# A change to a kernel

A Trainium2 kernel in Tile. Each change is traced through the code before it is run; then its result is given, and at the end why.

## The inputs

From the reference program:

~~~python
D_MODEL = 1024
BATCH = 1
SEQ = 1024
DEPTH = 2
DEC_BATCH = 8
DEC_SEQ = 8
PAST_LEN = 8192
PAGE_SIZE = 128
N_EVEN = (DEPTH + 1) // 2
N_ODD = DEPTH // 2
D_A = D_MODEL
CONV_W = 31
H_B = 8
DK_B = 128
DV_B = 128
D_B = H_B * DV_B
CHUNK_B = 64
D_C = 2 * D_MODEL
H_C = 8
DG_C = D_C // H_C
CHUNK_C = 128
EPS = 1e-6
HK_B = H_B * DK_B
D_IN_AB = 3 * D_A + 2 * HK_B + 2 * D_B
SPLIT_AB = [D_A, 2 * D_A, 3 * D_A, 3 * D_A + HK_B, 3 * D_A + 2 * HK_B, 3 * D_A + 2 * HK_B + D_B]
kernel_name = 'hybrid_conformerconv_hgrn2_gmlp_decode_step'
_first_inputs = setup_inputs
_narrow_inputs = setup_inputs
~~~

The reference program's inputs, by name, type and shape:

~~~text
x_prompt: float32 [1, 1024, 1024]
x_sample: float32 [8, 8, 1024]
state_conv: float32 [1, 8, 30, 1024]
state_hgrn: float32 [1, 8, 8, 128, 128]
norm_ab: float32 [1, 1024]
w_in_ab: float32 [1, 1024, 7168]
conv_w: float32 [1, 31, 1024]
conv_b: float32 [1, 1024]
ln_a_g: float32 [1, 1024]
ln_a_b: float32 [1, 1024]
lb_logits: float32 [2, 1024]
onorm_b: float32 [1, 8, 128]
w_out_ab: float32 [1, 2048, 1024]
norm_c: float32 [1, 1024]
w_in_c: float32 [1, 1024, 6144]
ln_c_g: float32 [1, 2048]
ln_c_b: float32 [1, 2048]
w_s: float32 [1, 8, 128, 128]
b_s: float32 [1, 8, 128]
w_out_c: float32 [1, 2048, 1024]
final_norm: float32 [1024]
~~~

## The kernel

This version passes the check below. Parts that the changes do not touch are left out, as marked.

~~~python
from collections import deque
from contextlib import ExitStack
import concourse.bass as bass
import concourse.tile as tile
from concourse import mybir
from concourse.masks import make_identity
from concourse._compat import with_exitstack
F32 = mybir.dt.float32
F32R = mybir.dt.float32r
I32 = mybir.dt.int32
AF = mybir.ActivationFunctionType
ALU = mybir.AluOpType
P = 128
D = 1024
NPR = 1024
NSB = 8
NSS = 8
NS = NSB * NSS
T = NPR + NS
KD = D // P
PIECES = ((0, 364), (364, 362), (726, 362))
FIRST = ((0, 256), (256, 416), (672, 416))
CW = 31
EPS = 1e-6
NFT = 31
AHEAD = 2
LAG = 1
PACE = 1.06
OUT_GAPS = (2, 3, 2, 4, 3, 3, 3, 3)
# ... lines 30 to 38 left out
):
    nc = tc.nc
    cst = ctx.enter_context(tc.tile_pool(name="cst", bufs=1))
    ftp = ctx.enter_context(tc.tile_pool(name="ftp", bufs=NFT))
    wrp = ctx.enter_context(tc.tile_pool(name="wrp", bufs=2))
    whp = ctx.enter_context(tc.tile_pool(name="whp", bufs=3))
    smp = ctx.enter_context(tc.tile_pool(name="smp", bufs=2))
    mmp = ctx.enter_context(tc.tile_pool(name="mmp", bufs=4, space=bass.MemoryType.PSUM))
    axp = ctx.enter_context(tc.tile_pool(name="axp", bufs=4, space=bass.MemoryType.PSUM))
    def ft(name, dt=F32, shape=(P, T)):
        return ftp.tile(list(shape), dt, tag="ft", name=name)
    def ta(name, shape, dt=F32):
        return smp.tile(list(shape), dt, tag="a", bufs=5, name=name)
    def tb(name, shape, dt=F32):
        return smp.tile(list(shape), dt, tag="b", bufs=10, name=name)
    def th(name, shape, dt=F32):
        return smp.tile(list(shape), dt, tag="h", bufs=6, name=name)
    def ps_mm(name):
        return mmp.tile([P, 512], F32, tag="mm", name=name)
    def ps_ax(name):
        return axp.tile([P, 512], F32, tag="ax", name=name)
    def dscr(name, n, w=T, p=P):
        return [tc.dram_tile([p, w], F32, name=f"{name}{i}") for i in range(n)]
# ... lines 62 to 65 left out
    def counted(f):
        def g(**kw):
            n = 1
            for d_ in kw["out"].shape[1:]:
                n *= d_
            clk["dve"] += 0.13 + n / 960
            return f(**kw)
        return g
# ... lines 74 to 80 left out
    mm = nc.tensor.matmul
# ... lines 82 to 85 left out
    def rows(t):
        return P if t < 8 else NS
    ident = cst.tile([P, P], F32, name="ident")
    make_identity(nc, ident)
    epsc = cst.tile([P, 1], F32, name="epsc")
    nc.vector.memset(epsc, EPS)
    warm = cst.tile([P, 1], F32, name="warm")
# ... lines 93 to 95 left out
    def split(hi, lo, src):
        act(out=hi, in_=src, func=AF.Copy)
        tt_op(out=lo, in0=src, in1=hi.bitcast(F32), op=ALU.subtract)
    def wload(spec):
        kind, w2d, rws, c0 = spec
        shape = {"u": [P, 8, P], "h": [P, 4, 256], "q": [P, 2, 512]}[kind]
        nk, nc_ = shape[1:]
        raw = wrp.tile(shape, F32, tag="wr", name="wr")
        load(out=raw, in_=w2d[rws * P:(rws + nk) * P, c0:c0 + nc_].rearrange("(k p) c -> p k c", p=P))
        return raw, shape
    def wsplit(rw, final=False):
        raw, shape = rw
        if not final:
            hi = whp.tile(shape, F32R, tag="wh", name="wh")
            lo = whp.tile(shape, F32R, tag="wl", name="wl")
        else:
            hi, lo = ft("fwh", F32R, shape), ft("fwl", F32R, shape)
        split(hi, lo, raw)
        return hi, lo
    VAL, GLU, AGT, QC, FC, IC, BGT = (1024 * i for i in range(7))
    wspecs = []
    def plan_u(w2d, c0):
        wspecs.append(("u", w2d, 0, c0))
    def plan_h(w2d, c0, r0=0, n=2):
        for q in range(n):
            wspecs.append(("h", w2d, r0 + 4 * q, c0))
    order0 = [("glu", 0, 0), ("glu", 1, 0), ("val", 0, 1), ("val", 1, 1)]
    for h in range(8):
# ... lines 124 to 154 left out
    def pump():
        if len(wraw) < 2 and wspecs:
            wraw.append((wload(wspecs.popleft()), clk["tick"]))
        if wraw and len(wready) + wuse[0] < 3 and clk["tick"] - wraw[0][1] >= 2:
            wready.append(wsplit(wraw.popleft()[0]))
    def prefetch(n):
        while len(wready) < n and (wraw or wspecs):
            wready.append(wsplit(wraw.popleft()[0] if wraw else wload(wspecs.popleft())))
    def wget(n=1, ahead=None):
        prefetch(n if here["manual"] else n + AHEAD)
        wuse[0] = n
        return [wready.popleft() for _ in range(n)]
    hand = ExitStack()
    hand.enter_context(tc.manual_schedule())
    here = {"manual": True, "exp": 0, "pre": False, "last": False, "kind": "glu"}
    wfirst = []
    gr = tb("gr", [8, P])
# ... lines 172 to 180 left out
    nab = cst.tile([P, 8], F32, name="nab")
# ... lines 182 to 184 left out
    def rsqrt_cols(dst, src, scale):
        tsc(out=dst, in0=src, scalar1=scale, scalar2=EPS, op0=ALU.mult, op1=ALU.add)
        act(out=dst, in_=dst, func=AF.Sqrt)
        nc.vector.reciprocal(out=dst, in_=dst)
    ss0 = cst.tile([P, 9], F32, name="ss0")
# ... lines 190 to 194 left out
    def squares(grp):
        for t in grp:
            n = rows(t)
            sc_ = ss0[0:n, t:t + 1]
            if t % 2 == 1:
                stt(out=junk[0][0:n, 0:D], in0=xt[t][0:n, :], scalar=1.0, in1=xt[t][0:n, :],
                    op0=ALU.mult, op1=ALU.mult, accum_out=sc_)
            else:
                act(out=junk[1][0:n, 0:D], in_=xt[t][0:n, :], func=AF.Square, accum_out=sc_)
# ... lines 204 to 217 left out
    def turned(grp, ks):
        c0 = grp[0] * P
        cn = sum(rows(t) for t in grp)
        for k in ks:
            pst = ps_ax("pst")
            for t in grp:
                n = rows(t)
                o = (t - grp[0]) * P
                if t < 4:
                    mm(pst[:, o:o + n], xt[t][:, k * P:(k + 1) * P], dg[t], start=True, stop=True)
                else:
                    nc.tensor.transpose(pst[:, o:o + n], xt[t][0:n, k * P:(k + 1) * P], ident[0:n, 0:n])
            hi = xh[k][:, c0:c0 + cn]
            act(out=hi, in_=pst[:, 0:cn], func=AF.Copy, scale=nab[:, k:k + 1])
            stt(out=xl[k][:, c0:c0 + cn], in0=pst[:, 0:cn], scalar=nab[:, k:k + 1], in1=hi.bitcast(F32),
                op0=ALU.mult, op1=ALU.subtract)
    early = {}
    sigs = {}
    def begun(i, j):
        c0, cn = FIRST[j]
        ps = ps_mm("ps")
        wh, wl = wfirst[i]
        for k in range(KD):
            mm(ps[:, 0:cn], wh[:, k, :], xh[k][:, c0:c0 + cn], start=(k == 0), stop=False)
            mm(ps[:, 0:cn], wh[:, k, :], xl[k][:, c0:c0 + cn], start=False, stop=False)
            mm(ps[:, 0:cn], wl[:, k, :], xh[k][:, c0:c0 + cn], start=False, stop=(k == KD - 1))
        early[i, j] = ps
    def gated_first(i, j):
        c0, cn = FIRST[j]
        act(out=sigs[i][:, c0:c0 + cn], in_=early.pop((i, j))[:, 0:cn], func=AF.Sigmoid)
    squares(groups[0])
    scales(groups[0])
# ... lines 250 to 275 left out
    oner = cst.tile([P, P], F32R, name="oner")
# ... lines 277 to 280 left out
    def select(t, pattern, base, cm):
        nc.gpsimd.affine_select(out=t, in_=t, pattern=pattern, compare_op=ALU.is_ge,
                                fill=0.0, base=base, channel_multiplier=cm)
# ... lines 284 to 286 left out
    mcaus = cst.tile([P, P], I32, name="mcaus")
    bmf = cst.tile([NS, NSB], F32, name="bmf")
# ... lines 289 to 291 left out
    bm4 = cst.tile([96, 4], F32, name="bm4")
# ... lines 293 to 296 left out
    msamp = cst.tile([NS, NS], I32, name="msamp")
    mblk = cst.tile([NS, NSB], I32, name="mblk")
    scm = cst.tile([P, 512 + NS], F32, name="scm")
# ... lines 300 to 302 left out
    repl = cst.tile([NSS, NSB, NSS], F32, name="repl")
    sct = []
    for g in range(2):
        t = cst.tile([P, 4, P], F32, name=f"sct{g}")
        nc.gpsimd.memset(t, 0.0)
        sct.append(t)
    scts = cst.tile([NS, NS], F32, name="scts")
    nc.gpsimd.memset(scts, 0.0)
    wsb = cst.tile([NS, NSB, NSS], F32, name="wsb")
# ... lines 312 to 324 left out
    prm = cst.tile([P, nrow], F32, name="prm")
    cwt = cst.tile([P, CW, KD], F32, name="cwt")
# ... lines 327 to 330 left out
    lbt = cst.tile([P, 4, KD], F32, name="lbt")
    tail = ft("tail", F32R, (P, KD, P))
    def col(o, i):
        return prm[:, o + i:o + i + 1]
# ... lines 335 to 368 left out
    def lbc(r, h):
        return lbt[:, r, h:h + 1]
    gens, pend = [], deque()
    bg = deque()
    def step():
        for g in list(gens):
            try:
                next(g)
            except StopIteration:
                gens.remove(g)
    def slot(ev, us, steps=True):
        while pend:
            pend.popleft()()
# ... lines 382 to 393 left out
    def unit_w(wks, ah, al, evac, pieces=PIECES, every=1):
        n_k = len(wks)
        for j, (c0, cn) in enumerate(pieces):
            ps = ps_mm("ps")
            cs = slice(c0, c0 + cn)
            for k, (wh, wl) in enumerate(wks):
                mm(ps[:, 0:cn], wh, ah[k][:, cs], start=(k == 0), stop=False)
                mm(ps[:, 0:cn], wh, al[k][:, cs], start=False, stop=False)
                mm(ps[:, 0:cn], wl, ah[k][:, cs], start=False, stop=(k == n_k - 1))
            if here["manual"]:
                here["pre"] = here["last"] and j == len(pieces) - 3
                slot(lambda c0=c0, cn=cn, ps=ps: evac(c0, cn, ps[:, 0:cn]), 3 * n_k * cn / 2400, j % every == 0)
            else:
                evac(c0, cn, ps[:, 0:cn])
    def unit(ah, al, evac, pieces=PIECES):
        (wh, wl), = wget()
        unit_w([(wh[:, k, :], wl[:, k, :]) for k in range(KD)], ah, al, evac, pieces)
    def tails(ah, al):
        t = ft("tail", F32R, (P, KD, P))
        for k in range(KD):
            nc.vector.tensor_copy(out=t[:, k, 0:NS], in_=ah[k][:, NPR:T].bitcast(F32))
            nc.vector.tensor_copy(out=t[:, k, NS:P], in_=al[k][:, NPR:T].bitcast(F32))
        return t
    def token_unit(ah, al, tail, evac):
        ws = wget(2)
        def w(k):
            return ws[k // 4][0][:, k % 4, :], ws[k // 4][1][:, k % 4, :]
        def done(ev, us):
            if here["manual"]:
                here["pre"] = False
                slot(ev, us)
            else:
                ev()
        for t in range(8):
            ps = ps_mm("ps")
            ts = slice(t * P, (t + 1) * P)
            for k in range(KD):
                wh, wl = w(k)
                mm(ps[:, 0:256], ah[k][:, ts], wh, start=(k == 0), stop=False)
                mm(ps[:, 0:256], ah[k][:, ts], wl, start=False, stop=False)
                mm(ps[:, 0:256], al[k][:, ts], wh, start=False, stop=(k == KD - 1))
            done(lambda t=t, ps=ps: evac(t, P, ps[:, 0:256]), 2.56)
        ps = ps_mm("ps")
        for k in range(KD):
            wh, wl = w(k)
            if k > 0:
                mm(ps[0:NS, 0:256], tail[:, k - 1, 0:NS], w(k - 1)[1], start=False, stop=False)
            if k == KD - 1:
                mm(ps[0:NS, 0:256], tail[:, k, 0:NS], wl, start=False, stop=False)
            mm(ps[:, 0:256], tail[:, k, :], wh, start=(k == 0), stop=(k == KD - 1))
        def last():
            tl = ta("tl", [NS, 256])
            act(out=tl, in_=ps[NS:P, 0:256], func=AF.Copy)
            tt_op(out=tl, in0=ps[0:NS, 0:256], in1=tl, op=ALU.add)
            return tl
        def tail_out(tl):
            evac(8, NS, tl)
            yield
        if here["manual"]:
            done(lambda: gens.append(tail_out(last())), 1.7)
        else:
            evac(8, NS, last())
    def act_evac(dst, func):
        return lambda a, n, ps: act(out=dst[:, a:a + n], in_=ps, func=func)
    def reload(src, name, dt=F32):
        t = ft(name, dt)
        load(out=t if dt == F32 else t.bitcast(F32), in_=src)
        return t
    y_d = dscr("y_d", KD)
    ag_d = dscr("ag_d", KD)
    bh_d = dscr("bh_d", KD)
    bl_d = dscr("bl_d", KD)
    stc = state_conv[0].rearrange("b r d -> (b r) d")
    SW = CW - 1 + NSS
    sts, hd, vrows = {}, {}, {}
    ln_a = {}
    heads_done = set()
    gens.append(params())
    def keep(dst, src):
        store(out=dst, in_=src)
        yield
    def conv(i, ab, ab_s):
        y = ft(f"y{i}")
        yp = y[:, 0:NPR]
        ysv = y[:, NPR:T].rearrange("p (b s) -> p b s", s=NSS)
        for j in range(CW):
            w = cwt[:, j, i:i + 1]
            if j == 0:
                tsc(out=yp, in0=ab[:, 0:NPR], scalar1=w, scalar2=col(o_cb, i), op0=ALU.mult, op1=ALU.add)
                tsc(out=ysv, in0=ab_s[:, :, 0:NSS], scalar1=w, scalar2=col(o_cb, i), op0=ALU.mult, op1=ALU.add)
            else:
                stt(out=yp, in0=ab[:, j:j + NPR], scalar=w, in1=yp, op0=ALU.mult, op1=ALU.add)
                stt(out=ysv, in0=ab_s[:, :, j:j + NSS], scalar=w, in1=ysv, op0=ALU.mult, op1=ALU.add)
            yield
        if i == 0:
            ln_a["sy"] = y
        else:
            tt_op(out=ln_a["sy"], in0=ln_a["sy"], in1=y, op=ALU.add)
        gens.append(keep(y_d[i], y))
        if i == KD - 1:
            gens.append(norm_a())
    def u_glu(i):
        if i >= 2:
            sigs[i] = ft("sg")
        for q in range(2):
            st = smp.tile([120, P], F32, tag="st", bufs=4, name="st")
            load(out=st, in_=stc[q * 120:(q + 1) * 120, i * P:(i + 1) * P])
            sts[i, q] = st
        if i < 2:
            gated_first(i, 1)
            begun(i, 2)
            wget()
            wuse[0] = 0
            slot(lambda: gated_first(i, 2), 4.2)
        else:
            unit(xh, xl, act_evac(sigs[i], AF.Sigmoid))
    def u_val(i):
        sg = sigs.pop(i)
        cc = slice(i * P, (i + 1) * P)
        ab = ft("ab")
        ab_s = smp.tile([P, NSB, SW], F32, tag="abs", bufs=3, name="abs")
        def pre():
            pst = ps_ax("pst")
            for q in range(2):
                nc.tensor.transpose(pst[:, q * 120:(q + 1) * 120], sts.pop((i, q)), ident[0:120, 0:120])
            nc.vector.memset(ab[:, 0:CW - 1], 0.0)
            yield
            act(out=ab_s[:, :, 0:CW - 1], in_=pst[:, 0:240].rearrange("p (b r) -> p b r", r=CW - 1), func=AF.Copy)
        def evac(a, n, ps):
            pn = min(a + n, NPR) - a
            tt_op(out=ab[:, CW - 1 + a:CW - 1 + a + pn], in0=ps[:, 0:pn], in1=sg[:, a:a + pn], op=ALU.mult)
            if pn < n:
                tt_op(out=ab_s[:, :, CW - 1:], in0=ps[:, pn:n].rearrange("p (b s) -> p b s", s=NSS),
                      in1=sg[:, NPR:T].rearrange("p (b s) -> p b s", s=NSS), op=ALU.mult)
        def post():
            bg.append(conv(i, ab, ab_s))
            ct = tb("ct", [P, NSB, NSS])
            act(out=ct, in_=ab_s[:, :, CW - 1:], func=AF.Copy)
            yield
            pst = ps_ax("pst")
            nc.tensor.transpose(pst[0:CW - 1, 0:P], ab[:, NPR:NPR + CW - 1], ident)
            nc.tensor.transpose(pst[0:NS, P:2 * P], ct.rearrange("p b s -> p (b s)"), ident)
            yield
            cv = ta("cv", [CW - 1, P])
            act(out=cv, in_=pst[0:CW - 1, 0:P], func=AF.Copy)
            cs = ta("cs", [NS, P])
            act(out=cs, in_=pst[0:NS, P:2 * P], func=AF.Copy)
            store(out=conv_prompt[0, 0, :, cc], in_=cv)
            store(out=conv_sample[0, :, CW - 1 - NSS:, cc], in_=cs)
        gens.append(pre())
        if i == 0:
            for j in range(3):
                c0, cn = FIRST[j]
                if j > 0:
                    begun(2, j)
                if j == 2:
                    wget()
                    wuse[0] = 0
                ev = lambda c0=c0, cn=cn, ps=early[2, j]: evac(c0, cn, ps[:, 0:cn])
                if j == 0:
                    pend.append(ev)
                else:
                    slot(ev, 4.2)
        else:
            unit(xh, xl, evac)
        gens.append(post())
    def chunks(t2):
        return ((t2[:, 0:NPR].rearrange("p (c s) -> p c s", s=64), 32, 16, 0),
                (t2[:, NPR:T].rearrange("p (c s) -> p c s", s=NSS), 4, 8, 16))
    def u_f(h):
        kk = ft("kk")
        hd[h] = {"k2": kk, "done": 0}
        def post():
            while not here["exp"]:
                yield
            bc = ft("bc")
            act(out=bc, in_=kk, func=AF.Ln, scale=lbc(1, h), bias=lbc(0, h))
            act(out=kk, in_=kk, func=AF.Identity, scale=lbc(2, h), bias=lbc(1, h))
            yield
            for a, n, m in ((0, 512, scm[:, 0:512]), (512, 512, scm[:, 0:512]), (NPR, NS, scm[:, 512:])):
                vscan(out=bc[:, a:a + n], data0=m, data1=bc[:, a:a + n],
                      initial=0.0, op0=ALU.mult, op1=ALU.add)
            e2 = ft("e2")
            for (bv, mid, cn, o), (ev, _, _, _) in zip(chunks(bc), chunks(e2)):
                tt_op(out=ev, in0=bv, in1=bv[:, :, mid:mid + 1].to_broadcast(list(bv.shape)), op=ALU.subtract)
            yield
            sm = smp.tile([P, 4, 24], F32, tag="sm", bufs=4, name="sm")
            for (bv, mid, cn, o), (ev, _, _, _) in zip(chunks(bc), chunks(e2)):
                for r, src, at in ((0, bv, mid), (1, ev, ev.shape[2] - 1), (2, bv, bv.shape[2] - 1)):
                    act(out=sm[:, r, o:o + cn], in_=src[:, :, at:at + 1].rearrange("p c o -> p (c o)"), func=AF.Exp)
            act(out=bc, in_=e2, func=AF.Exp)
            hd[h].update(e1=bc, sm=sm)
            act(out=e2, in_=e2, func=AF.Exp, scale=-1.0)
            yield
            tt_op(out=kk, in0=kk, in1=e2, op=ALU.mult)
            dc = sm[:, 2, 0:16].rearrange("p (b c) -> p b c", c=2)
            tt_op(out=sm[:, 3, 0:8], in0=dc[:, :, 0], in1=dc[:, :, 1], op=ALU.mult)
        unit(xh, xl, act_evac(kk, AF.Sigmoid))
        gens.append(post())
    def u_i(p):
        vr = {}
        vrows[p] = vr
        def evac(t, n, ps):
            if t == 8:
                vr[8] = ta("vs", [NS, 256])
            else:
                if t % 4 == 0:
                    vr["w"] = ft("va", F32, (P, 4, 256))
                vr[t] = vr["w"][:, t % 4, :]
            act(out=vr[t], in_=ps, func=AF.Silu)
        token_unit(xh, xl, tail, evac)
    def u_q(h):
        q2 = ft("q2")
        hd[h]["q2"] = q2
        def evac(a, n, ps):
            tt_op(out=q2[:, a:a + n], in0=ps, in1=hd[h]["e1"][:, a:a + n], op=ALU.mult)
        unit(xh, xl, evac)
        hd[h]["o"] = ft("o")
        gens.extend([states(h, 0), states(h, 1), decode(h)])
    def states(h, g):
        d = hd[h]
        k2, q2, sm, vr, o_t = d["k2"], d["q2"], d["sm"], vrows[h // 2], d["o"]
        hs = slice((h % 2) * P, (h % 2) * P + P)
        gs = slice(g * 512, (g + 1) * 512)
        for _ in range(g * LAG):
            yield
        q4, k3 = th("q4", [P, 8, 64]), th("k3", [P, 8, 64])
        for dst, src, r in ((k3, k2, 1), (q4, q2, 0)):
            tt_op(out=dst, in0=src[:, gs].rearrange("p (c s) -> p c s", s=64),
                  in1=sm[:, r, 8 * g:8 * g + 8, None].to_broadcast([P, 8, 64]), op=ALU.mult)
        for _ in range(LAG):
            yield
        sc = ps_ax("sc")
        for b in range(4):
            cs = slice((4 * g + b) * P, (4 * g + b + 1) * P)
            mm(sc[:, b * P:(b + 1) * P], k2[:, cs], q2[:, cs], start=True, stop=True)
            mm(sc[0:64, b * P + 64:(b + 1) * P], k3[:, 2 * b, :], q4[:, 2 * b + 1, :], start=True, stop=True)
        yield
        vpred(out=sct[g], mask=mcaus[:, None, :].to_broadcast([P, 4, P]),
              data=sc.rearrange("p (b t) -> p b t", b=4))
        for b in range(4):
            act(out=k3[:, 2 * b, :], in_=k3[:, 2 * b, :], func=AF.Copy, scale=sm[:, 2, 8 * g + 2 * b + 1:8 * g + 2 * b + 2])
        kp = ps_ax("kp")
        for b in range(4):
            nc.tensor.transpose(kp[:, b * P:(b + 1) * P],
                                k3[:, 2 * b:2 * b + 2, :].rearrange("p c s -> p (c s)"), ident)
        yield
        kt = th("kt", [P, 512])
        act(out=kt, in_=kp, func=AF.Copy)
        dp = ps_ax("dp")
        for b in range(4):
            mm(dp[:, b * P:(b + 1) * P], kt[:, b * P:(b + 1) * P], vr[4 * g + b][:, hs], start=True, stop=True)
        for b in range(4):
            act(out=q4[:, 2 * b + 1, :], in_=q4[:, 2 * b + 1, :], func=AF.Copy,
                scale=sm[:, 2, 8 * g + 2 * b:8 * g + 2 * b + 1])
        yield
        s_in = []
        for b in range(4):
            s_p = d.get("s")
            s_in.append(s_p)
            s_n = tb("Sn", [P, P])
            dpb = dp[:, b * P:(b + 1) * P]
            if s_p is None:
                vcopy(out=s_n, in_=dpb)
            else:
                stt(out=s_n, in0=s_p, scalar=sm[:, 3, 4 * g + b:4 * g + b + 1], in1=dpb,
                    op0=ALU.mult, op1=ALU.add)
            d["s"] = s_n
        op = ps_ax("op")
        for b in range(4):
            bs = slice(b * P, (b + 1) * P)
            mm(op[:, bs], vr[4 * g + b][:, hs], sct[g][:, b, :], start=True, stop=s_in[b] is None)
            if s_in[b] is not None:
                mm(op[:, bs], s_in[b], q4[:, 2 * b:2 * b + 2, :].rearrange("p c s -> p (c s)"),
                   start=False, stop=True)
        yield
        act(out=o_t[:, g * 512:(g + 1) * 512], in_=op, func=AF.Copy)
        if g == 1:
            store(out=hgrn_prompt[0, 0, h], in_=d["s"])
        d["done"] += 1
    def decode(h):
        d = hd[h]
        k2, q2, sm, o_t = d["k2"], d["q2"], d["sm"], d["o"]
        hs = slice((h % 2) * P, (h % 2) * P + P)
        for _ in range(LAG):
            yield
        s0 = ft("s0", F32, (P, NSB, P))
        load(out=s0, in_=state_hgrn[0, :, h].rearrange("b d v -> d b v"))
        vs = vrows[h // 2][8]
        k3s, q4s = tb("k3s", [P, NS]), tb("q4s", [P, NS])
        for dst, src, r in ((k3s, k2, 1), (q4s, q2, 0)):
            tt_op(out=dst.rearrange("p (b s) -> p b s", s=NSS), in0=src[:, NPR:T].rearrange("p (b s) -> p b s", s=NSS),
                  in1=sm[:, r, 16:24, None].to_broadcast([P, NSB, NSS]), op=ALU.mult)
        sc = ps_ax("sc")
        mm(sc[0:NS, 0:NS], k2[:, NPR:T], q2[:, NPR:T], start=True, stop=True)
        v3s = []
        for q in range(2):
            rs = slice(32 * q, 32 * q + 32)
            v3 = tb("v3", [96, P], F32R)
            act(out=v3[0:32, :], in_=vs[rs, hs], func=AF.Copy)
            act(out=v3[32:64, :], in_=vs[rs, hs], func=AF.Copy)
            v3s.append(v3)
        yield
        vpred(out=scts, mask=msamp, data=sc[0:NS, 0:NS])
        ks = ta("ks", [P, 2, 3, 32], F32R)
        k3q = k3s.rearrange("p (q r) -> p q r", q=2)
        act(out=ks[:, :, 0, :], in_=k3q, func=AF.Copy)
        act(out=ks[:, :, 2, :], in_=k3q, func=AF.Copy)
        for q in range(2):
            rs = slice(32 * q, 32 * q + 32)
            tt_op(out=v3s[q][64:96, :], in0=vs[rs, hs], in1=v3s[q][rs, :].bitcast(F32), op=ALU.subtract)
        yield
        tt_op(out=ks[:, :, 1, :], in0=k3q, in1=ks[:, :, 0, :].bitcast(F32), op=ALU.subtract)
        ksf = ks.rearrange("p q a r -> p q (a r)").bitcast(F32)
        kp = ps_ax("kp")
        for q in range(2):
            nc.tensor.transpose(kp[0:96, q * P:(q + 1) * P], ksf[:, q, :], ident)
        vms = []
        for q in range(2):
            vm = th("vm", [96, 4, P], F32R)
            for b in range(4):
                act(out=vm[:, b, :], in_=v3s[q].bitcast(F32), func=AF.Copy, scale=bm4[:, b:b + 1])
            vms.append(vm)
        yield
        kts = ta("kts", [96, 2, P], F32R)
        act(out=kts.rearrange("p q d -> p (q d)"), in_=kp[0:96, 0:2 * P], func=AF.Copy)
        op = ps_ax("op")
        mm(op[:, 0:NS], vs[:, hs], scts, start=True, stop=False)
        for b in range(NSB):
            mm(op[:, b * NSS:(b + 1) * NSS], s0[:, b, :], q4s[:, b * NSS:(b + 1) * NSS], start=False, stop=(b == NSB - 1))
        dps = [ps_ax("dp0"), ps_ax("dp1")]
        for q in range(2):
            mm(dps[q], kts[:, q, :], vms[q].rearrange("p b v -> p (b v)"), start=True, stop=True)
        yield
        act(out=o_t[:, NPR:T], in_=op[:, 0:NS], func=AF.Copy)
        for b in range(NSB):
            stt(out=s0[:, b, :], in0=s0[:, b, :], scalar=sm[:, 2, 16 + b:17 + b],
                in1=dps[b // 4][:, (b % 4) * P:(b % 4 + 1) * P], op0=ALU.mult, op1=ALU.add)
        d["done"] += 1
        yield
        store(out=hgrn_sample[0, :, h].rearrange("b d v -> d b v"), in_=s0)
    def u_bg(h):
        gt = ft("gt")
        unit(xh, xl, act_evac(gt, AF.Silu))
        gens.append(norm_b(h, gt))
    def norm_b(h, gt):
        d = hd[h]
        while d["done"] < 3 or not (here["pre"] or h >= 6):
            yield
        o_t = d["o"]
        sq = ft("sq")
        act(out=sq, in_=o_t, func=AF.Square)
        sh = ft("sh", F32R)
        act(out=sh, in_=sq, func=AF.Copy)
        yield
        sl = ft("sl", F32R)
        tt_op(out=sl, in0=sq, in1=sh.bitcast(F32), op=ALU.subtract)
        yield
        mps = []
        for a, n in PIECES:
            mp = ps_ax("mp")
            mm(mp[:, 0:n], oner, sh[:, a:a + n], start=True, stop=False)
            mm(mp[:, 0:n], oner, sl[:, a:a + n], start=False, stop=True)
            mps.append(mp)
        yield
        for (a, n), mp in zip(PIECES, mps):
            act(out=sq[:, a:a + n], in_=mp[:, 0:n], func=AF.Ln, scale=1.0 / P, bias=epsc)
        yield
        yield
        act(out=sq, in_=sq, func=AF.Exp, scale=-0.5)
        yield
        stt(out=o_t, in0=o_t, scalar=col(o_on, h), in1=sq, op0=ALU.mult, op1=ALU.mult)
        tt_op(out=gt, in0=gt, in1=o_t, op=ALU.mult)
        yield
        bh, bl = ft("bh", F32R), ft("bl", F32R)
        act(out=bh, in_=gt, func=AF.Copy)
        yield
        tt_op(out=bl, in0=gt, in1=bh.bitcast(F32), op=ALU.subtract)
        store(out=bh_d[h], in_=bh.bitcast(F32))
        yield
        store(out=bl_d[h], in_=bl.bitcast(F32))
        heads_done.add(h)
    def u_ag(i):
        agt = ft("agt")
        def evac(a, n, ps):
            act(out=agt[:, a:a + n], in_=ps, func=AF.Silu)
            if a + n == T:
                store(out=ag_d[i], in_=agt)
        unit(xh, xl, evac)
    yrs, ags = {}, {}
    ah, al = [], []
    ln_ok = []
    def y_ahead(i, ag=False):
        if i < KD:
            yrs[i] = reload(y_d[i], "yr")
            if ag:
                ags[i] = reload(ag_d[i], "agr")
    def sums(s, fin):
        mps = []
        for a, n in PIECES[0:2]:
            mps.append(ps_ax("mp"))
            mm(mps[-1][:, 0:n], one1, s[:, a:a + n], start=True, stop=True)
        yield
        for j, (a, n) in enumerate(PIECES):
            fin(a, n, mps[j])
            if j == 0:
                a, n = PIECES[2]
                mps.append(ps_ax("mp"))
                mm(mps[-1][:, 0:n], one1, s[:, a:a + n], start=True, stop=True)
            if j == 1:
                yield
    def norm_a():
        yield
        mean = ft("mean")
        yield from sums(ln_a.pop("sy"), lambda a, n, mp: act(out=mean[:, a:a + n], in_=mp[:, 0:n], func=AF.Copy, scale=1.0 / D))
        yield
        while not ln_ok:
            yield
        y_ahead(0)
        ys, sqs = {}, {}
        for r in range(KD + 2):
            if 4 <= r < KD:
                yield
            if r < KD:
                y_ahead(r + 1)
                ys[r] = yrs.pop(r)
                tt_op(out=ys[r], in0=ys[r], in1=mean, op=ALU.subtract)
            if 1 <= r <= KD:
                sqs[r - 1] = ft("sq")
                act(out=sqs[r - 1], in_=ys.pop(r - 1), func=AF.Square)
            if r >= 3:
                tt_op(out=sqs[0], in0=sqs[0], in1=sqs.pop(r - 2), op=ALU.add)
            yield
        rs = ft("rs")
        def fin(a, n, mp):
            act(out=rs[:, a:a + n], in_=mp[:, 0:n], func=AF.Ln, scale=1.0 / D, bias=epsc)
        y_ahead(0, True)
        yield from sums(sqs.pop(0), fin)
        act(out=rs, in_=rs, func=AF.Exp, scale=-0.5)
# ... lines 833 to 835 left out
        for r in range(KD):
            gens.append(gated(r, yrs.pop(r), ags.pop(r), mean, rs))
            yield
            y_ahead(r + 1, True)
            for _ in range(OUT_GAPS[r] - 1):
                yield
# ... lines 842 to 857 left out
    def resid_load(m):
        xr = ft("xr", F32, (P, 8, P))
        load(out=xr, in_=xp2[:, m * P:(m + 1) * P].rearrange("(t p) c -> p t c", p=P))
        xrs = smp.tile([NS, P], F32, tag="st", bufs=4, name="xrs")
        load(out=xrs, in_=xs2[:, m * P:(m + 1) * P])
        xrl[m] = xr, xrs
# ... lines 864 to 868 left out
        def turn(t0, n):
            pst = ps_ax("pst")
            for o in range(0, n, P):
                r = min(P, n)
                src = xr[:, (t0 + o) // P, :] if n > NS else xrs
                nc.tensor.transpose(pst[:, o:o + r], src, ident[0:r, 0:r])
            psts.append(pst)
        def out(j):
            t0, n = cuts[j]
            act(out=x1[m][:, t0:t0 + n], in_=psts[j][:, 0:n], func=AF.Copy)
# ... lines 879 to 888 left out
    def reload_b(j, to):
        to[0].append(reload(bh_d[j], "oh", F32R))
        to[1].append(reload(bl_d[j], "ol", F32R))
# ... lines 892 to 897 left out
            def reloads():
                for j in range(4):
                    reload_b(j, bhl)
                    if j in (1, 2):
                        yield
# ... lines 903 to 907 left out
    def accum(xs):
        def evac(m):
            xm = xs[m]
            return lambda a, n, ps: tt_op(out=xm[:, a:a + n], in0=ps, in1=xm[:, a:a + n], op=ALU.add)
        return evac
    def out_part(ah, al, evac, ahead=None):
        for mg in range(4):
            (wh, wl), = wget()
            for s in range(2):
                m = 2 * mg + s
                if ahead is not None:
                    ahead(m)
                ms = slice(s * P, (s + 1) * P)
                unit_w([(wh[:, k, ms], wl[:, k, ms]) for k in range(4)], ah, al, evac(m), every=2)
    nxt = {}
    def fetch(ks, hd_, ld_):
        nxt[ks[0]] = ([], [])
        def ahead(m):
            if m < 4:
                nxt[ks[0]][0].append(reload(hd_[ks[m]], "oh", F32R))
                nxt[ks[0]][1].append(reload(ld_[ks[m]], "ol", F32R))
        return ahead
# ... lines 930 to 933 left out
    def ahead_x(m):
        if m >= 4:
            while m not in heads_done:
                step()
            reload_b(m, second)
        if m + 2 < KD:
            resid_load(m + 2)
        if m + 1 < KD:
            gens.append(resid(m + 1))
    def ready(n):
        while len(al) < n:
            step()
        return ah[n - 4:n], al[n - 4:n]
# ... lines 947 to 967 left out
    for mg in range(4):
        (wh, wl), = wget()
        for s in range(2):
            m = 2 * mg + s
            ms = slice(s * P, (s + 1) * P)
            xm = x1[m]
            unit_w([(wh[:, k, ms], wl[:, k, ms]) for k in range(4)], bh, bl, accum(x1)(m))
# ... lines 975 to 988 left out
    def rsqrt_bcast(dst, s):
        for a, n in PIECES:
            mp = ps_ax("mp")
            mm(mp[:, 0:n], one1, s[:, a:a + n], start=True, stop=True)
            act(out=dst[:, a:a + n], in_=mp[:, 0:n], func=AF.Sqrt, scale=1.0 / D, bias=epsc)
            nc.vector.reciprocal(out=dst[:, a:a + n], in_=dst[:, a:a + n])
    mp = ps_ax("mp")
    for t in range(9):
        n = rows(t)
        mm(mp[0:n, t:t + 1], s2[:, t * P:t * P + n], one1[:, 0:1], start=True, stop=True)
    rc = cst.tile([P, 9], F32, name="rc1")
    rsqrt_cols(rc[:, 0:8], mp[:, 0:8], 1.0 / D)
# ... lines 1001 to 1006 left out
    bst = cst.tile([P, 9, 8, 6], F32, name="bst")
# ... lines 1008 to 1011 left out
        def evac(t, n, ps):
            dst = vs if t == 8 else (va, vb)[t // 4][:, t % 4, :]
            act(out=dst, in_=ps, func=AF.Gelu_apprx_tanh, scale=rc[0:n, t:t + 1])
            nc.vector.bn_stats(out=bst[0:n, t, g, :], in_=dst)
# ... lines 1016 to 1023 left out
    mv = cst.tile([P, 9, 2], F32, name="mv")
    for t in range(9):
        nc.vector.bn_aggr(out=mv[0:rows(t), t, :], in_=bst[0:rows(t), t, :, :])
    rv = cst.tile([P, 9], F32, name="rv")
    nm = cst.tile([P, 9], F32, name="nm")
    for n, ts in ((P, slice(0, 8)), (NS, slice(8, 9))):
        rsqrt_cols(rv[0:n, ts], mv[0:n, ts, 1], 1.0)
        stt(out=nm[0:n, ts], in0=mv[0:n, ts, 0], scalar=-1.0, in1=rv[0:n, ts], op0=ALU.mult, op1=ALU.mult)
# ... lines 1032 to 1035 left out
    def head_load(h):
        c0 = h * 256
        wst = smp.tile([P, P], F32, tag="st", bufs=4, name="wst")
        load(out=wst, in_=w_s[0, h])
        bsb = smp.tile([P, P], F32, tag="st", bufs=4, name="bsb")
# ... lines 1041 to 1047 left out
        gb = [smp.tile([P, 256], F32, tag="gb", name="gb") for _ in range(2)]
        load(out=gb[0], in_=ln_c_g[0:1, c0:c0 + 256].to_broadcast([P, 256]))
        load(out=gb[1], in_=ln_c_b[0:1, c0:c0 + 256].to_broadcast([P, 256]))
        return wst, bsb, va, vb, vs, gb
    def prepare(h, wst, bsb, va, vb, vs, gb):
        c0 = h * 256
        pst = ps_ax("pst")
        nc.tensor.transpose(pst[:, 0:P], wst, ident)
# ... lines 1056 to 1063 left out
        for t, dst in ((7, gmlp_v_prompt[0, 0]), (8, gvs)):
# ... lines 1065 to 1067 left out
            tt_op(out=vo[0:n, :], in0=vo[0:n, :], in1=gb[1][0:n, :], op=ALU.add)
            store(out=dst[:, c0:c0 + 256], in_=vo[0:n, :])
        yield
        pst = ps_ax("pst")
        mm(pst[:, 0:P], one1, wsT, start=True, stop=True)
        mm(pst[0:NS, P:P + NSS], repl.rearrange("p b s -> p (b s)"), wsT[0:NSS, 0:NSS], start=True, stop=True)
        cb = []
        for d in range(2):
# ... lines 1076 to 1078 left out
        ws8 = smp.tile([NS, NSS], F32, tag="ws8", name="ws8")
# ... lines 1080 to 1083 left out
    def mixed(h, d, wsT, cb, vr):
        mx = ft("mx")
        ds_ = slice(d * P, (d + 1) * P)
        gc = col(o_lcg, 2 * h + d)
        for g in range(2):
            mp = ps_ax("mp")
            for b in range(4):
                mm(mp[:, b * P:(b + 1) * P], vr[4 * g + b][:, ds_], wsT, start=True, stop=True)
            stt(out=mx[:, g * 512:(g + 1) * 512].rearrange("p (b t) -> p b t", b=4),
                in0=mp.rearrange("p (b t) -> p b t", b=4), scalar=gc,
                in1=cb[d][:, None, :].to_broadcast([P, 4, P]), op0=ALU.mult, op1=ALU.add)
        mp = ps_ax("mp")
        mm(mp[:, 0:NS], vr[8][:, ds_], wsb.rearrange("p b s -> p (b s)"), start=True, stop=True)
        stt(out=mx[:, NPR:T].rearrange("p (b s) -> p b s", s=NSS),
            in0=mp[:, 0:NS].rearrange("p (b s) -> p b s", s=NSS), scalar=gc,
            in1=cb[d][:, None, 0:NSS].to_broadcast([P, NSB, NSS]), op0=ALU.mult, op1=ALU.add)
        return mx
    def scaled(dst):
        return lambda a, n, ps: tt_op(out=dst[:, a:a + n], in0=ps, in1=rb[:, a:a + n], op=ALU.mult)
# ... lines 1103 to 1134 left out
    def ahead0(m):
        if m + 2 < KD:
            x2.append(reload(x1_d[m + 2], f"x2_{m + 2}"))
        f1(m)
# ... lines 1139 to 1145 left out
    load(out=fg, in_=final_norm[None, :].to_broadcast([P, D]))
    fw = [[wsplit(wload(("q", wo1, PARTS1[3][0] + 2 * q, 512 * c)), True) for q in range(2)] for c in range(2)]
    ss3 = cst.tile([P, 9, 3], F32, name="ss3")
    for t in range(9):
        n = rows(t)
        ts = slice(t * P, t * P + n)
        xo = ft("xo", F32, (P, D))
        for c in range(2):
# ... lines 1154 to 1158 left out
        for c in range(2):
            gs = slice(512 * c, 512 * c + 512)
            ps = ps_mm("ps")
            for k in range(4):
# ... lines 1163 to 1177 left out
_INS = ['x_prompt', 'x_sample', 'state_conv', 'state_hgrn', 'norm_ab', 'w_in_ab', 'conv_w', 'conv_b',
        'ln_a_g', 'ln_a_b', 'lb_logits', 'onorm_b', 'w_out_ab', 'norm_c', 'w_in_c', 'ln_c_g', 'ln_c_b',
        'w_s', 'b_s', 'w_out_c', 'final_norm']
_OUTS = [((1, 1024, 1024), 'float32'), ((8, 8, 1024), 'float32'), ((1, 1, 30, 1024), 'float32'),
         ((1, 1, 8, 128, 128), 'float32'), ((1, 1, 128, 2048), 'float32'), ((1, 8, 30, 1024), 'float32'),
         ((1, 8, 8, 128, 128), 'float32'), ((1, 8, 8, 2048), 'float32')]
def kernel(**inputs):
# ... lines 1185 to 1191 left out
    for name in _INS:
        a = _np.ascontiguousarray(inputs[name])
        arrays[f"in_{name}_dram"] = a
        args.append(nc.dram_tensor(f"in_{name}_dram", a.shape, _mybir.dt.from_np(a.dtype), kind="ExternalInput").ap())
    for i, (shape, dtype) in enumerate(_OUTS):
        dt = _mybir.dt.from_np(_np.dtype(dtype))
        args.append(nc.dram_tensor(f"out_{i}_dram", shape, dt, kind="ExternalOutput").ap())
# ... lines 1199 to 1204 left out
~~~

## The check

Each version is built for the chip and then run in the instruction-level simulator with its race detector on. The run must end, and the outputs must be finite and agree with the reference within bounds. A version can fail by a data race, a semaphore race, a deadlock, NaN or inf, wrong values, a read of memory that it has not written, or a refusal by the build. The simulator fills memory that was never written with NaN and refuses most reads of bytes that still belong to an earlier tile. Tile gives a tile its slot at its first write; tiles of one tag take their slots in the order in which the code first writes them, while other ready work may be reordered; a deadlock over slots is found when the kernel is built.

## Change 1, to the kernel above

~~~diff
--- before.py
+++ after.py
@@ -625,8 +625,9 @@
             yield
         sc = ps_ax("sc")
         for b in range(4):
-            cs = slice((4 * g + b) * P, (4 * g + b + 1) * P)
-            mm(sc[:, b * P:(b + 1) * P], k2[:, cs], q2[:, cs], start=True, stop=True)
+            c0 = (4 * g + b) * P
+            mm(sc[0:64, b * P:b * P + 64], k2[:, c0:c0 + 64], q2[:, c0:c0 + 64], start=True, stop=True)
+            mm(sc[64:P, b * P + 64:(b + 1) * P], k2[:, c0 + 64:c0 + P], q2[:, c0 + 64:c0 + P], start=True, stop=True)
             mm(sc[0:64, b * P + 64:(b + 1) * P], k3[:, 2 * b, :], q4[:, 2 * b + 1, :], start=True, stop=True)
         yield
         vpred(out=sct[g], mask=mcaus[:, None, :].to_broadcast([P, 4, P]),
~~~

### Trace

1. The single hunk is in `states(h, g)`, in the `for b in range(4)` loop. One 128×128 matmul into `sc[:, b*P:(b+1)*P]` becomes two 64×64 matmuls, into `sc[0:64, bP:bP+64]` and `sc[64:P, bP+64:(b+1)P]`. It touches the PSUM tile `sc` (tag "ax", one bank, [128, 512] fp32) and slices of `k2` and `q2`. The `k3`/`q4` matmul stays. Pools, tags and yields are unchanged.

2. Operands. `k2` and `q2` are `ft` tiles [128, 1088] fp32 in SBUF. Both new matmuls contract over all 128 partitions, with 64 stationary and 64 moving columns.
- g=0, b=0: c0=0, columns 0:64 and 64:128.
- g=0, b=3: c0=384, columns 384:448 and 448:512.
- g=1, b=3: c0=896, columns 896:960 and 960:1024, inside NPR.

These are the columns that the old `cs` covered, written in `u_f` and `u_q`.

3. Is an output at partition 64 legal? The Trainium skill, "TensorE: Matmul & The Clock Gate", says the column tile position follows the output's start partition at 0/32/64/96 and the row position follows the operands' start. Here the tiles are (0,0) and (0,64), so the operand is legal. All three matmuls use the same rows, so the hazard of different row tiles writing one bank does not arise. That page also says matmuls start and end in program order.

4. Accumulation bits. Every matmul has `start=True, stop=True`. A start clears bits and not data, and then overwrites. No matmul adds onto `sc`, so the first 64×64 block keeps its data when the third matmul starts in the same quadrants.

5. Coverage of `sc` per block b after the change:
- rows 0:64, columns 0:64: first new matmul;
- rows 64:128, columns 64:128: second new matmul;
- rows 0:64, columns 64:128: the `k3`/`q4` matmul;
- rows 64:128, columns 0:64: nothing.

For b=0 the hole is partitions 64–127, columns 0–63. For b=1 it is columns 128–191, for b=2 columns 256–319, and for b=3 columns 384–447. The removed matmul wrote all 128×128, these bytes included.

6. Are the needed values preserved? Rows are key tokens and columns are query tokens. The hole holds keys of the later chunk against queries of the earlier one, which a causal mask drops. The construction of `mcaus` is left out and is not checked here. The two diagonal blocks are the same products as before. The upper-right block was already overwritten by the `k3`/`q4` matmul. The kept values are therefore unchanged, and wrong values are not the concern.

7. Does anything read the hole? The next lines are `vpred(out=sct[g], mask=mcaus[:, None, :].to_broadcast([P, 4, P]), data=sc.rearrange("p (b t) -> p b t", b=4))`. The `data` operand names all 128 partitions × 512 columns of `sc`. The mask is a separate operand and does not narrow that access pattern. The four holes, 64 partitions × 256 bytes each, lie inside the read. The definition of `vpred` is left out, but its operand is printed.

8. What do those bytes hold? `sc = ps_ax("sc")` takes one of 4 slots of tag "ax". No memset or other write to `sc` stands between the allocation and `vpred`. Before `states(0, 0)` runs, `turned` takes a `pst = ps_ax("pst")` for each k and writes `pst[:, o:o + n]` over all 128 partitions from column 0. `pre()` and `post()` in `u_val` take further "ax" tiles. Many more than 4 tiles have passed through, so the bank that `sc` receives has been used, and partitions 64–127, columns 0–63 were last written under an earlier tile's name. The simulator refuses most reads of bytes that still belong to an earlier tile.

9. Could NaN come first? Not here: by step 8 the hole was already written under earlier tiles. The mask should keep the hole's values out of `sct[g]`, whose masked part stays at the zero from `nc.gpsimd.memset(t, 0.0)`. The stale ownership from step 8 is met at the read itself, ahead of any use of the value.

10. Remaining places. No wait goes with the removed matmul: `vpred` depends on all writers of `sc`, and Tile orders same-bank pairs of two engines, which covers the PE writes against the VectorE read. The number and order of "ax" tiles are the same, so slot allocation is unaffected. `decode` reads only `sc[0:NS, 0:NS]` of its own tile, which it writes fully.

11. Weighing. The build should accept the new matmuls (step 3), and the arithmetic is preserved (steps 4 and 6). One fault holds on every schedule: the full-tile `data` read of `vpred` covers partitions 64–127, columns 0–63 of each block, which the new `sc` never writes. It should be met at the first `vpred` in `states(0, 0)`, as a read of bytes still held by an earlier "ax" tile. The remaining doubt is whether the simulator checks masked-off elements of a predicated copy; the Trainium skill does not say.

Verdict before the run: it reads memory that it has not written, or goes out of bounds (chance of passing: 10 in 100).

### Result

The version read memory that it had not written, or went out of bounds.

~~~text
RuntimeError: Attempt to read data for psum tensor sc_1585 (id: 69) accessed memory that's potentially conflicting with
  - pst_289 (line 59, id: 16)
  - pst_410 (line 59, id: 26)
  - pst_610 (line 59, id: 33)
~~~

## Trying a fix

Steps 7 and 8 found this: `sc_1585` is the tile that `vpred` reads whole, and `pst_289`, `pst_410` and `pst_610` are earlier tiles from `ps_ax`, whose return is line 59. The four unwritten blocks need a write; zeroing them leaves the counted `vpred` and its pacing alone.

~~~diff
--- before.py
+++ after.py
@@ -631,4 +631,5 @@
             mm(sc[0:64, b * P + 64:(b + 1) * P], k3[:, 2 * b, :], q4[:, 2 * b + 1, :], start=True, stop=True)
         yield
+        nc.vector.memset(sc[64:P, :].rearrange("p (b t) -> p b t", b=4)[:, :, 0:64], 0.0)
         vpred(out=sct[g], mask=mcaus[:, None, :].to_broadcast([P, 4, P]),
               data=sc.rearrange("p (b t) -> p b t", b=4))
~~~

The memset covers partitions 64 to 127 and columns 0 to 63 of each of the four blocks, so with the three matmuls per block every byte that `vpred` reads is written. No matmul into `sc` follows, and Tile orders the memset after them and before the read. No slot or pacing count changes. The remaining risks are the strided PSUM write and a fault in the partition-64 matmuls that the first error hid; both look small. Chance of passing: 90 in 100.

The patched version passed the check.

The run confirms that zeroing the four blocks removes the refused read and that the outputs stay in bounds; it was not run on a chip. The patch cures the reported read and keeps the split, but adds a VectorE write of elements that the mask is expected to drop. If the mask does drop them, the memset changes no output and serves only the check. A narrower `vpred` would be another place to mend. That `vpred` is "counted" was a guess at left-out lines.

## Why change 1 failed

The rule that decides the case comes from the check: most reads of bytes that still belong to an earlier tile are refused. The two runs show that a mask given as a separate operand does not narrow that test of `data`. In the original kernel the same `vpred` was protected by the full 128×128 matmul of each block.

On a chip, harm depends on `mcaus` discarding those elements. A causal mask would, but its construction is not printed and a chip was not run, so the matter stays open.

The trace in hindsight. Steps 5, 7 and 8 decided it. Step 6 rested on the left-out construction of `mcaus`, and so did the mask part of step 9; step 7 rested in part on the left-out definition of `vpred`. Step 8 inferred the earlier owners from `turned` and `u_val` without the left-out call sites. The result settles the doubt of step 11: the simulator checks the whole `data` operand. The build accepted the outputs at partition 64, as step 3 expected, and the patched version, which keeps both 64×64 matmuls, passed with them. Whether the mask keeps the hole out of `sct[g]` is not settled. The kernel before the change passed with products in those blocks and the patched version passed with zeros there, which fits a mask that drops them but does not replace the left-out construction.

To carry over. When a matmul into a recycled PSUM tile is cut into smaller blocks, list the partitions and columns still written and compare them with the full access pattern of each reader, a masked copy's `data` operand included.
